# A change to a kernel

A Trainium2 kernel in raw Bass. Each change is traced through the code before it is run; then its result is given, and at the end why.

## The inputs

From the reference program:

~~~python
D_MODEL = 1024
BATCH = 1
SEQ = 256
DEPTH = 2
CHUNK = 64
N_MEM = 256
NORM_EPS = 1e-6
NEG_BIG = -1e30
GATE_CLIP = 60.0
MIX_WIDTH = D_MODEL
POOL_WIDTH = MIX_WIDTH // 2
POOL_WINDOWS = (2, 4, 8, 16)
POOL_GROUPS = len(POOL_WINDOWS)
POOL_GROUP_DIM = POOL_WIDTH // POOL_GROUPS
REC_WIDTH = MIX_WIDTH - POOL_WIDTH
REC_EXPAND = 128
REC_HEADS = REC_WIDTH // REC_EXPAND
REC_HEAD_DIM = REC_WIDTH // REC_HEADS
ATT_HEADS = 16
ATT_HEAD_DIM = MIX_WIDTH // ATT_HEADS
BAND_CHUNKS = 8
BAND = (BAND_CHUNKS + 1) * CHUNK
REL_CLIP = 256
MEM_HEADS = 4
MEM_HEAD_DIM = D_MODEL // MEM_HEADS
FF_DIM = 4 * D_MODEL
N_EVEN = (DEPTH + 1) // 2
N_ODD = DEPTH // 2
N_A_LAYERS = DEPTH // 2
N_B_LAYERS = DEPTH - N_A_LAYERS
HEAD_DIM = 64
SB_HEADS = D_MODEL // HEAD_DIM
SWA_Q_HEADS = D_MODEL // HEAD_DIM
SWA_KV_HEADS = 4
SWA_GROUP = SWA_Q_HEADS // SWA_KV_HEADS
WINDOW = 128
Q_BLOCK = 128
D_FF = 2816
ROPE_THETA = 10000.0
RMS_EPS = 1e-6
FFN_RES_SCALE = 0.5
def setup_inputs(seed=0):
    out = dict(first_inputs(seed))
    for name, value in second_inputs(seed + 1).items():
        if name != "x":
            out[name + "_2"] = value
    return out
def setup_inputs(seed=0):
    import zlib
    import numpy as np
    out = dict(_drawn_inputs(seed))
    spreads = {}
    factors = {'rec_out_gain': 2.774,
     'rel_bias': 4.163,
     'ffn1_norm_2': 8.0,
     'mix_norm_2': 8.0,
     'ffn2_norm_2': 8.0,
     'kv_norm_2': 8.0,
     'swa_sinks_2': 200.0,
     'final_norm_2': 23.749}
    for name, (base, spread) in spreads.items():
        noise = np.random.default_rng([zlib.crc32(name.encode()), seed]).standard_normal(out[name].shape)
        drawn = base * np.exp(spread * noise) if base else spread * noise
        out[name] = __import__('jax').numpy.asarray(drawn.astype(out[name].dtype))
    for name, factor in factors.items():
        out[name] = (out[name] * factor).astype(out[name].dtype)
    return out
~~~

## The kernel

This version passes the check below. Parts that the changes do not touch are left out, as marked.

~~~python
from contextlib import ExitStack
import numpy as np
import concourse.bass as bass
from concourse import mybir
P = 128
S = 256
TB = S // P
D = 1024
KT = D // P
CH = 256
RAW = 3
RING = 3
# ... lines 13 to 19 left out
LEVELS = (64, 32, 16, 8, 4, 2, 1)
# ... lines 21 to 36 left out
def constants():
# ... lines 38 to 43 left out
    for m in LEVELS:
# ... lines 45 to 65 left out
    for b in range(TB):
        qq = q[b][:, None]
        kk = tok[None, :]
        seen = slice(0, (b + 1) * P)
# ... lines 70 to 89 left out
def build(nc, a, out):
# ... lines 91 to 100 left out
    def sem(name):
        return ctx.enter_context(nc.semaphore(name))
    with ctx:
# ... lines 104 to 110 left out
        at_h, at_l, mem_h, mem_l = (t[:, :, i, :] for t in (at_hl, mem_hl) for i in range(2))
        hid_h = sb("hid_h", [P, 3, 2 * S], f32r)
        hid_l = sb("hid_l", [P, 3, 2 * S], f32r)
# ... lines 114 to 121 left out
        Y = ctx.enter_context(nc.psum_tensor("Y", [P, 4, 512], f32))
# ... lines 123 to 129 left out
        def tiles(ap, n):
            return ap.rearrange("p (a b) -> p a b", a=n)
        room(0, 0)
        u_t, f_t, v_t, g_t = (tiles(room(TB * 512), TB) for _ in range(4))
        q_d, k_d = (tiles(room(4 * S), 4) for _ in range(2))
        fall = [room(4 * S) for _ in range(2)]
# ... lines 136 to 138 left out
        span_c = room(len(LEVELS) * P)
        pair_c = room(len(LEVELS) * P)
        after_c = room(P)
        upto_c = room(P)
# ... lines 143 to 148 left out
        flat = "p a b -> p (a b)"
        pool_c = [both[0].rearrange(flat), fall[0]]
        pooled = both[1]
        mem_x = tiles(arena[:, 4 * TB * 512:4 * TB * 512 + TB * D], TB)
        exp_f = k_d.rearrange(flat)
        soft_f = fall[1]
# ... lines 155 to 189 left out
        up_used = sem("up_used")
        y_ready = sem("y_ready")
        squared = sem("squared")
        guessed = sem("guessed")
        x_ready = sem("x_ready")
        xn_ready = sem("xn_ready")
        xt_ready = sem("xt_ready")
        at_hi = sem("at_hi")
        at_lo = sem("at_lo")
        first_gain_in, first_ones_set, first_gain_ready = sem("first_gain_in"), sem("first_ones_set"), sem("first_gain_ready")
        half_in = [sem(f"half_in{i}") for i in range(HALVED)]
        half_hi, half_lo = sem("half_hi"), sem("half_lo")
        gains_in = [sem(f"gains_in{i}") for i in range(2)]
        gate_summed, up_summed = sem("gate_summed"), sem("up_summed")
        front_ready, front_turned, front_hi = sem("front_ready"), sem("front_turned"), sem("front_hi")
        hid_hi = sem("hid_hi")
        hid_lo = sem("hid_lo")
        act_seq = sem("act_seq")
        dve_seq = sem("dve_seq")
        tokens_in = [sem(f"tokens_in{b}") for b in range(TB)]
# ... lines 210 to 215 stand in the diff
        bias_in = [sem(f"bias_in{i}") for i in range(2)]
        lb_shifted, lb_exp = sem("lb_shifted"), sem("lb_exp")
        clipped, gates_exp, lb_scaled = sem("clipped"), sem("gates_exp"), sem("lb_scaled")
        gates_ln, keys_ready, decays_ready = sem("gates_ln"), sem("keys_ready"), sem("decays_ready")
        keys_shared, keys_exp = sem("keys_shared"), sem("keys_exp")
        keys_turned, keys_copied = sem("keys_turned"), sem("keys_copied")
        gated = sem("gated")
        pool_ready, pool_copied = sem("pool_ready"), sem("pool_copied")
        mix_ready, mix_hi, mix_lo = sem("mix_ready"), sem("mix_hi"), sem("mix_lo")
        level_sum, level_exp, level_both = sem("level_sum"), sem("level_exp"), sem("level_both")
        level_score, level_used = sem("level_score"), sem("level_used")
        rec_ready, rec_squared, rec_meaned = sem("rec_ready"), sem("rec_squared"), sem("rec_meaned")
        rec_guessed, rec_normed, rec_turned = sem("rec_guessed"), sem("rec_normed"), sem("rec_turned")
        rec_hi, rec_lo = sem("rec_hi"), sem("rec_lo")
        scores_ready = sem("scores_ready")
        scores_scaled = sem("scores_scaled")
        scores_max = sem("scores_max")
        probs_ready = sem("probs_ready")
        probs_scaled = sem("probs_scaled")
        probs_turned = sem("probs_turned")
# ... lines 236 to 256 left out
        def wide_col(name, l, c):
            part, first = c % 2 * 512, c // 2 * 512
            return weight(name, l)[part:part + 512, first:first + 512].rearrange("(k p) n -> p k n", p=P)
# ... lines 260 to 266 left out
        def by_parts(name):
            return [(name, 0, 4 * "qkv".index(part[0]) + int(part[1]), "N" if part[0] == "v" else "T", "at") for part in PARTS]
# ... lines 269 to 282 left out
        even_to = [wide(g_t, 0), wide(g_t, 1), None, f_t, None, u_t, halves(q_d, 0), halves(q_d, 1), None, v_t]
        qkv_to = [wide(vt, int(part[1])) if part[0] == "v" else halves(qT if part[0] == "q" else kT, int(part[1])) for part in PARTS]
# ... lines 285 to 341 left out
        before, so_far = [], dict(norm=0, rms=0, xn=0, turned=0, x=0, y=0, chunk=0, copied=0, hid=0,
                                  hid_hi=0, up=0, head=0, ctx=0, rot=0, front=0, summed=0)
        for s in net:
            before.append((s, Counts(**so_far)))
            for k, v in counts(s).items():
                so_far[k] += v
        N_CHUNKS = so_far["chunk"]
        REL_TURNS, GLU_TURNS = (N_REL - 2) // 3, (N_GLU - 2) // 2
        gain_done = []
        for s, at in before:
            if s[0] in ("post", "meanwhile"):
                gain_done.append((x_ready, at.x + TB))
            if s[0] in ("norm", "even_cols", "meanwhile"):
                gain_done.append((xn_ready, at.xn + TB))
        def behind_post(at):
            return Counts(at.norm + 1, at.rms + 1, at.xn, at.turned, at.x + 2, at.y, at.chunk, at.copied, at.hid,
                          at.hid_hi, at.up, at.head, at.ctx, at.rot, at.front, at.summed)
        SEEN_BLOCKS = ((0, P), (P, SEEN))
        def backwards(ap):
            return ap.rearrange("p (a b) -> p a b", b=P)[:, :, ::-1]
        def stick_bank(h):
            return C[:, h % 4, :]
        def halves_of(pair):
# ... lines 365 to 370 stand in the diff
        def part_bank(i):
            return Y[:, i % 2, :]
        def att_bank(p):
            return Y[:, 2 + p % 2, 0:S] if p < 5 else C[:, (p - 5) % 2, 0:S]
        def ctx_bank(kind, i):
            if kind == "mem":
                return Y[:, i, :] if i < 2 else C[:, i - 2, :]
        block = ctx.enter_context(nc.Block())
        @block.sync
        def _(sp):
            def load(src, slot, at, first=False):
                if not first:
                    sp.wait_ge(lo_split, at - RAW + 1)
                sp.dma_start(raw[:, slot, :].rearrange("p (k n) -> p k n", k=src.shape[1]), src) \
                    .then_inc(loaded[slot], 16)
            def load_halves(src, n):
                to = raw[:, n, :].rearrange("p (k n) -> p k n", k=KT)
                sp.dma_start(to[:, 0:4, :], src[:, 0:4, :]).then_inc(half_in[n], 16)
                sp.dma_start(to[:, 4:8, :], src[:, 4:8, :]).then_inc(loaded[n], 16)
            sp.dma_start(first_row, gain_rows[0][None, :]).then_inc(first_gain_in, 16)
# ... lines 391 to 441 left out
        def _(pool):
# ... lines 443 to 454 left out
            for s, at in before:
# ... lines 456 to 462 left out
                if s[0] == "even_cols":
# ... lines 464 to 468 left out
                    for to, src in ((og, a["rec_out_gain"][0].partition_broadcast(P)),
                                    (pool_w, a["pool_w"][0].rearrange("g c d -> c g d")),
                                    (pscale, a["pool_scale_by_group"]), (after_c, a["after"]), (upto_c, a["upto"]),
                                    (span_c, a["span"]), (pair_c, a["pair"])):
                        pool.dma_start(to, src).then_inc(even_in, 16)
# ... lines 474 to 482 left out
                elif s[0] == "att" and s[1] == "band":
# ... lines 484 to 486 left out
                    table = a["rel_reversed"]
                    def load_bias(p):
# ... lines 489 to 492 left out
                        for q, keys in ((0, S), (64, 192)):
                            src = bass.AP(table.tensor, first + q, [[1, 64], [2 * REL + 1, 2], [1, keys]])
# ... lines 495 to 514 left out
        def _(act):
# ... lines 516 to 522 left out
            def hi(n, t=None):
# ... lines 524 to 529 left out
                nc.scalar.activation(w_hi[:, n % RING, :], raw[:, n % RAW, :], ACT.Copy).then_inc(hi_split, 1)
            def hi_front(n):
                act.wait_ge(half_in[n], 16)
                nc.scalar.activation(w_hi[:, n, 0:1024], raw[:, n, 0:1024], ACT.Copy).then_inc(half_hi, 1)
            def hi_back(n):
                act.wait_ge(loaded[n], 16)
                nc.scalar.activation(w_hi[:, n, 1024:2048], raw[:, n, 1024:2048], ACT.Copy).then_inc(hi_split, 1)
            def guess(src, b, at, shift=0):
# ... lines 538 to 543 left out
                nc.scalar.activation(stat[:, 2, j:j + 1], stat[:, 1, j:j + 1], ACT.Exp, scale=-0.5).then_inc(guessed, 1)
# ... lines 545 to 555 left out
            def norm_hi(to, at, banks, blocks=range(TB)):
                for b in blocks:
                    for h in range(2):
                        act.wait_ge(xt_ready, at.turned + 2 * b + h + 1)
                        nc.scalar.activation((mem_h if to == "mem" else at_h)[:, 4 * h:4 * h + 4, b * P:(b + 1) * P],
                                             tiles(banks[:, 2 * b + h, :], 4), ACT.Copy).then_inc(at_hi, 1)
# ... lines 562 to 584 left out
            def norm(to, at, double, behind_rows):
                norm_guess(to, at, behind_rows)
                if double:
                    act.wait_ge(kdup_ready, 1)
                    nc.scalar.activation(kdup, C[:, 2:4, :].rearrange("p a (b c) -> p (a b) c", b=2), ACT.Copy) \
# ... lines 590 to 606 left out
            def copied(i, specs, to, at):
                if specs[i][3] == "W":
                    if to[i] is not None:
                        first = (i - 1) % 4
                        act.wait_ge(chunk_done, at.chunk + i + 1)
                        nc.scalar.activation(to[i], C[:, first:first + 2, :], ACT.Copy).then_inc(cols_copied, 2)
                    return
                act.wait_ge(chunk_done, at.chunk + i + 1)
                f = ACT.Silu if specs is even_cols and i < 2 else ACT.Copy
                src = Y[:, 2, :] if specs is even_cols and i == 0 else C[:, i % 4, :]
                nc.scalar.activation(to[i], tiles(src, 2), f).then_inc(cols_copied, 1)
            def part_copied(i, kind, at):
                act.wait_ge(chunk_done, at.chunk + i + 1)
                to, src, size = qkv_to[i], tiles(part_bank(i), 2), 64 ** -0.5 if PARTS[i][0] == "q" else 1.0
                if kind == "band" and PARTS[i][0] == "q":
                    to, src = backwards(to.rearrange(flat)), tiles(part_bank(i), 4)
                nc.scalar.activation(to, src, ACT.Copy, scale=size).then_inc(cols_copied, 1)
# ... lines 624 to 640 left out
            def kv_cols_(to, at):
                for i in range(2):
# ... lines 643 to 646 left out
                    nc.scalar.activation(to[i], tiles(Y[:, 3 * i, :], 2), ACT.Copy).then_inc(cols_copied, 1)
# ... lines 648 to 650 left out
            def front_out(at):
                act.wait_ge(front_turned, at.front + 1)
                return nc.scalar.activation(hid_h[:, 0, :], Y[:, 2, :], ACT.Copy)
            def relu_ff(at, same):
                n = at.chunk
                def units(j, t=None):
# ... lines 657 to 661 left out
                    nc.scalar.activation(hid_h[:, j % 3, :], relu[j % 3], ACT.Square).then_inc(hid_hi, 1)
# ... lines 663 to 671 left out
                def two(j, t=None):
# ... lines 673 to 675 left out
                with nc.scalar.Fori(0, REL_TURNS, 2) as t:
                    for j in range(1, 7):
                        two(j, t)
                for j in range(1 + 3 * REL_TURNS, N_REL - 1):
                    two(j)
# ... lines 681 to 704 left out
            def contexts(i, at, kind):
# ... lines 706 to 709 left out
                if kind == "mem":
                    nc.scalar.activation(at_h[:, 2 * i:2 * i + 2, :], tiles(ctx_bank(kind, i), 2), ACT.Copy).then_inc(ctx_hi, 1)
                elif kind == "band":
                    nc.scalar.activation(tiles(att_pair(0, i), 2), backwards(att_bank(i)), ACT.Copy).then_inc(ctx_hi, 1)
                else:
                    nc.scalar.activation(att_pair(0, i), att_bank(i), ACT.Copy).then_inc(ctx_hi, 1)
            def softmax(heads, at):
                h0 = at.head
                for i in range(heads + 4):
                    if i < heads:
# ... lines 720 to 722 left out
                        for b in range(TB):
                            j = 2 * i + b
                            last = nc.scalar.activation(pr[i % 3][:, b * S:(b + 1) * S], C[:, i % 2, b * S:(b + 1) * S], ACT.Exp,
                                                        bias=a_stat[:, 0, j:j + 1], scale=0.0625, accum_out=a_stat[:, 1, j:j + 1])
                        last.then_inc(probs_ready, 1)
                    if 2 <= i < heads + 2:
# ... lines 729 to 732 left out
                        nc.scalar.activation(pT[k % 2], C[:, 2 + k % 2, :], ACT.Copy).then_inc(probs_copied, 1)
                    if i >= 3 and i - 3 < heads:
                        contexts(i - 3, at, "mem")
            def exps(kind, p, at):
# ... lines 737 to 741 left out
                for h in (2 * p, 2 * p + 1):
                    for b, (first, end) in enumerate(SEEN_BLOCKS):
                        j = 2 * h + b
                        last = nc.scalar.activation(pair_pr[p % 3][:, h % 2, first:end], seen[h % 4][:, first:end], ACT.Exp,
                                                    bias=a_stat[:, 0, j:j + 1], accum_out=a_stat[:, 1, j:j + 1])
                    if kind == "swa" and h % 2 == 1:
                        last = nc.scalar.activation(a_stat[:, 3, 4 * p:4 * p + 4], a_stat[:, 3, 4 * p:4 * p + 4], ACT.Exp)
                    last.then_inc(probs_ready, 1)
            def swa(to, at):
                n = at.chunk
                def query(c):
                    act.wait_ge(chunk_done, n + c + 1)
                    nc.scalar.activation(to[c], tiles(part_bank(c), 2), ACT.Copy).then_inc(cols_copied, 1)
# ... lines 755 to 781 left out
            def softplus(p):
                for h in (2 * p, 2 * p + 1):
                    act.wait_ge(folded, h + 1)
                    nc.scalar.activation(band_sc[h % 4], band_sc[h % 4], ACT.Exp, scale=-1.0).then_inc(fold_exp, 1)
# ... lines 786 to 788 left out
            def weights(p):
                for h in (2 * p, 2 * p + 1):
# ... lines 791 to 793 left out
                    nc.scalar.activation(head_pT[h % 4], stick_bank(h)[:, 0:SEEN], ACT.Exp).then_inc(weights_ready, 1)
# ... lines 795 to 804 left out
                    if j - 1 in SCORES_BEHIND:
                        if kind == "band":
                            exps("band", SCORES_BEHIND[j - 1], at)
                        else:
                            softplus(SCORES_BEHIND[j - 1])
                    hi(at.chunk + j + AHEAD)
            def even_cols_(specs, to, at):
                f = f_t.rearrange(flat)
                for i in range(len(specs)):
                    hi(at.chunk + i + AHEAD)
                    copied(i, specs, to, at)
                    if i == 1:
                        exp_and_ln()
                        act.wait_ge(lb_shifted, 1)
                        nc.scalar.activation(not_lb, lb, ACT.Exp).then_inc(lb_exp, 1)
                        norm_guess("mem", at)
                    elif i == 4:
                        norm_hi("mem", at, Y)
                        act.wait_ge(clipped, 1)
                        again(nc.scalar.activation(soft_f, f, ACT.Abs))
                        again(nc.scalar.activation(soft_f, soft_f, ACT.Exp, scale=-1.0))
# ... lines 826 to 831 stand in the diff
                        act.wait_ge(pool_ready, 1)
                        nc.scalar.activation(pooled, Y[:, 2:4, :].rearrange("p a (b c) -> p (a b) c", b=2), ACT.Copy) \
                            .then_inc(pool_copied, 1)
                    elif i == 8:
                        act.wait_ge(lb_scaled, 1)
                        nc.scalar.activation(xn[:, 0, :], xn[:, 0, :], ACT.Ln, bias=1.0).then_inc(gates_ln, 1)
                        act.wait_ge(keys_turned, 1)
                        for b in range(TB):
                            last = nc.scalar.activation(k_d[:, :, b * P:(b + 1) * P], tiles(Y[:, b, :], 4), ACT.Copy)
                        last.then_inc(keys_copied, 1)
                        act.wait_ge(mix_ready, 1)
                        for g in range(4):
                            last = nc.scalar.activation(hid_pairs[0][:, g, :], Y[:, 2 + g // 2, g % 2 * S:(g % 2 + 1) * S], ACT.Copy,
# ... lines 845 to 856 stand in the diff
                last.then_inc(rec_squared, 1)
                act.wait_ge(rec_meaned, 1)
                again(nc.scalar.activation(h_stat[:, 1, :], h_stat[:, 0, :], ACT.Ln, bias=eps[:, 0:1], scale=1.0 / P))
                nc.scalar.activation(h_stat[:, 2, :], h_stat[:, 1, :], ACT.Exp, scale=-0.5).then_inc(rec_guessed, 1)
                hi(at.chunk + AHEAD)
                for b in range(TB):
                    act.wait_ge(rec_turned, b + 1)
                    nc.scalar.activation(at_h[:, 4:8, b * P:(b + 1) * P], tiles(C[:, b, :], 4), ACT.Copy).then_inc(rec_hi, 1)
                hi(at.chunk + 1 + AHEAD)
            act.wait_ge(setup, 1)
            exp_and_ln()
            for i, (s, at) in enumerate(before):
                behind = net[i - 2 if net[i - 1][0] == "add" else i - 1][0] in ("rows", "att", "swa", "relu_ff", "swiglu")
                if s == ("norm", "same") or s[0] == "post" and net[i + 1] == ("norm", "ahead"):
                    continue
                elif s == ("norm", "ahead") and net[i - 1][0] == "post":
                    post_ahead(before[i - 1][1], at)
                elif s == ("norm", "ahead"):
                    add_ahead(at)
                elif s[0] == "norm":
# ... lines 877 to 903 left out
        def _(dve):
# ... lines 905 to 910 left out
            def lo(n, t=None):
# ... lines 912 to 914 left out
                V.tensor_tensor(w_lo[:, n % RING, :], raw[:, n % RAW, :], w_hi[:, n % RING, :].bitcast(f32),
                                ALU.subtract).then_inc(lo_split, 1)
            def lo_front(n):
                dve.wait_ge(half_hi, n + 1)
                V.tensor_tensor(w_lo[:, n, 0:1024], raw[:, n, 0:1024], w_hi[:, n, 0:1024].bitcast(f32),
                                ALU.subtract).then_inc(half_lo, 1)
            def lo_back(n):
                dve.wait_ge(hi_split, n + 1)
                V.tensor_tensor(w_lo[:, n, 1024:2048], raw[:, n, 1024:2048], w_hi[:, n, 1024:2048].bitcast(f32),
                                ALU.subtract).then_inc(lo_split, 1)
# ... lines 925 to 929 left out
            def rms(b, at, shift):
                j = 2 * at.rms + b
                guess, v4, part, r = (stat[:, k, j:j + 1] for k in (2, 3, 4, 6))
                dve.wait_ge(guessed, j + 1 + shift)
                again(V.scalar_tensor_tensor(part, guess, v4, guess, ALU.mult, ALU.mult))
                again(V.scalar_tensor_tensor(r, part, 3.0, guess, ALU.add, ALU.mult))
            def scaled(src, b, at, same=False, shift=0):
# ... lines 937 to 941 left out
                if at.norm == 0:
                    dve.wait_ge(first_gain_ready, 1)
                    return V.scalar_tensor_tensor(xn[:, b, :], src, stat[:, 6, j:j + 1], Y[:, 0:2, :].rearrange(flat), ALU.mult, ALU.mult)
# ... lines 945 to 950 left out
            def norm_lo(to, at, banks, blocks=range(TB), some=range(2)):
                h, l = (mem_h, mem_l) if to == "mem" else (at_h, at_l)
                for b in blocks:
                    for k in some:
                        dve.wait_ge(at_hi, at.turned + 2 * b + k + 1)
                        part = (slice(None), slice(4 * k, 4 * k + 4), slice(b * P, (b + 1) * P))
                        V.tensor_tensor(l[part], tiles(banks[:, 2 * b + k, :], 4), h[part].bitcast(f32),
                                        ALU.subtract).then_inc(at_lo, 1)
# ... lines 959 to 974 left out
            def post_scale(b, at, shift=0):
                again(scaled(Y[:, 2 * b:2 * b + 2, :].rearrange(flat), b, at, shift=shift))
# ... lines 977 to 1011 left out
            def add(factor, at, blocks=range(TB)):
                for b in blocks:
# ... lines 1014 to 1017 left out
                    V.scalar_tensor_tensor(x[:, b, :], Y[:, 2 * b:2 * b + 2, :].rearrange(flat), factor, x[:, b, :],
# ... lines 1019 to 1022 left out
            def front_out(at, turned_hi, count):
                dve.wait_ge(turned_hi, count)
                V.tensor_tensor(hid_l[:, 0, :], Y[:, 2, :], hid_h[:, 0, :].bitcast(f32), ALU.subtract).then_inc(hid_lo, 1)
            def relu_ff(at):
                n = at.chunk
                def units(j, t=None):
# ... lines 1029 to 1031 left out
                    V.tensor_tensor(hid_l[:, j % 3, :], full[j % 3], hid_h[:, j % 3, :].bitcast(f32),
                                    ALU.subtract).then_inc(hid_lo, 1)
# ... lines 1034 to 1038 left out
                def two(j, t=None):
# ... lines 1040 to 1042 left out
                with nc.vector.Fori(0, REL_TURNS, 2) as t:
                    for j in range(1, 7):
                        two(j, t)
                for j in range(1 + 3 * REL_TURNS, N_REL - 1):
                    two(j)
            def swiglu(at):
                n = at.chunk
                def units(j, t=None):
# ... lines 1051 to 1057 left out
                    V.tensor_tensor(hid_h[:, j % 2, :], up, relu[j % 2], ALU.mult).then_inc(up_used, 1)
                    dve.wait_ge(up_used, step(2, at.up + j))
                    V.tensor_tensor(hid_l[:, j % 2, :], full[j % 2], hid_h[:, j % 2, :].bitcast(f32),
                                    ALU.subtract).then_inc(hid_lo, 1)
# ... lines 1062 to 1087 left out
            def contexts(i, at, kind):
                dve.wait_ge(ctx_hi, at.ctx + i + 1)
                if kind == "mem":
                    V.tensor_tensor(at_l[:, 2 * i:2 * i + 2, :], tiles(ctx_bank(kind, i), 2),
                                    at_h[:, 2 * i:2 * i + 2, :].bitcast(f32), ALU.subtract).then_inc(ctx_lo, 1)
                elif kind == "band":
                    V.tensor_tensor(tiles(att_pair(1, i), 2), backwards(att_bank(i)), tiles(att_pair(0, i).bitcast(f32), 2),
                                    ALU.subtract).then_inc(ctx_lo, 1)
                else:
                    V.tensor_tensor(att_pair(1, i), att_bank(i), att_pair(0, i).bitcast(f32), ALU.subtract).then_inc(ctx_lo, 1)
            def softmax(heads, at):
                h0 = at.head
                for i in range(heads + 5):
                    if i < heads:
                        two = slice(2 * i, 2 * i + 2)
# ... lines 1103 to 1105 left out
                        V.reduce_max(a_stat[:, 4, two], tiles(C[:, i % 2, :], 2), X).then_inc(scores_scaled, 1)
                        dve.wait_ge(scores_scaled, h0 + i + 1)
                        V.tensor_scalar(a_stat[:, 0, two], a_stat[:, 4, two], -0.0625, None, ALU.mult).then_inc(scores_max, 1)
                    if 1 <= i <= heads:
                        k = i - 1
                        two = slice(2 * k, 2 * k + 2)
                        dve.wait_ge(probs_ready, h0 + k + 1)
                        again(V.reciprocal(a_stat[:, 2, two], a_stat[:, 1, two]))
# ... lines 1114 to 1119 left out
            def maxima(kind, p, at, bank):
                h0 = at.head
                seen = band_sc if kind == "band" else swa_sc
                four = slice(4 * p, 4 * p + 4)
                if kind == "band":
                    dve.wait_ge(bias_in[p % 2], 32 * (p // 2 + 1))
                for h in (2 * p, 2 * p + 1):
# ... lines 1127 to 1129 left out
                    for b, (first, end) in enumerate(SEEN_BLOCKS):
# ... lines 1131 to 1134 left out
                        ins = V.tensor_tensor_reduce(
                            out=seen[h % 4][:, first:end], in0=bank(h)[:, first:end], in1=added, scale=size,
# ... lines 1137 to 1146 left out
            def shares(kind, p, at):
                four = slice(4 * p, 4 * p + 4)
# ... lines 1149 to 1158 left out
            def swa(at):
                n, bank = at.chunk, lambda h: C[:, h % 2, :]
# ... lines 1161 to 1164 left out
                maxima("swa", 0, at, bank)
                maxima("swa", 1, at, bank)
# ... lines 1167 to 1169 left out
                maxima("swa", 2, at, bank)
                lo(n + 4)
                probs_out(0, at)
                maxima("swa", 3, at, bank)
# ... lines 1174 to 1179 left out
                maxima("swa", 4, at, bank)
# ... lines 1181 to 1184 left out
                maxima("swa", 5, at, bank)
                contexts(2, at, "swa")
                probs_out(3, at)
                maxima("swa", 6, at, bank)
# ... lines 1189 to 1191 left out
                maxima("swa", 7, at, bank)
# ... lines 1193 to 1238 left out
            def rope_(t, c, done, bank=None):
                turned_to = Y[:, c if bank is None else bank, :]
# ... lines 1241 to 1256 left out
            def even_cols_(n, at):
                f = f_t.rearrange(flat)
                by_block = lambda t: t[:, None, :].broadcast_to([P, TB, 512])
                for i in range(n):
                    lo(at.chunk + i + AHEAD)
                    if i == 0:
                        dve.wait_ge(lb_in, 16)
                        V.tensor_tensor(lb, lb, lb, ALU.subtract).then_inc(lb_shifted, 1)
# ... lines 1265 to 1269 left out
                    elif i == 3:
# ... lines 1271 to 1273 left out
                        again(V.tensor_tensor(lb, not_lb, not_lb, ALU.subtract))
# ... lines 1275 to 1277 left out
                        norm_lo("mem", at, Y)
                    elif i == 5:
                        dve.wait_ge(even_in, 16 * 7)
                        by_head = g_t.rearrange("p b (h d) -> p (b h) d", h=4)
                        V.tensor_tensor(by_head, by_head, og[:, None, :].broadcast_to([P, 8, P]), ALU.mult).then_inc(gated, 1)
                    elif i == 6:
                        dve.wait_ge(gates_exp, 1)
                        again(V.scalar_tensor_tensor(soft_f, f, 0.0, soft_f, ALU.min, ALU.subtract))
                        V.tensor_tensor(key, soft_f, f, ALU.subtract).then_inc(keys_shared, 1)
                    elif i == 7:
                        V.tensor_tensor(tiles(xn[:, 0, :], 2), tiles(exp_f, 2), by_block(lb), ALU.mult).then_inc(lb_scaled, 1)
                        dve.wait_ge(keys_exp, 1)
                        V.tensor_tensor(tiles(key, 2), tiles(key, 2), by_block(not_lb), ALU.mult).then_inc(keys_ready, 1)
                    elif i == 8:
                        dve.wait_ge(gates_ln, 1)
                        dve.wait_ge(keys_shared, 1)
                        V.tensor_tensor(f, soft_f, xn[:, 0, :], ALU.add).then_inc(decays_ready, 1)
                        dve.wait_ge(mix_hi, 1)
                        for g in range(4):
                            last = V.scalar_tensor_tensor(hid_pairs[1][:, g, :], Y[:, 2 + g // 2, g % 2 * S:(g % 2 + 1) * S],
                                                          pscale[:, g:g + 1], hid_pairs[0][:, g, :].bitcast(f32),
# ... lines 1299 to 1304 stand in the diff
                        if l >= 2:
                            dve.wait_ge(level_score, l)
                        m = P if l == 0 else LEVELS[l - 1]
                        by_half = lambda t, k: t.rearrange(flat).rearrange("p (j two m) -> p j two m", two=2, m=m)[:, :, k, :]
                        decay = tiles(fall[l % 2], 4)
                        V.tensor_tensor(by_half(both[l % 2], 0), by_half(k_d, 0), by_half(decay, 0), ALU.mult)
                        V.tensor_tensor(by_half(both[l % 2], 1), by_half(q_d, 1), by_half(decay, 1), ALU.mult).then_inc(level_both, 1)
                    if l == 0:
                        dve.wait_ge(level_score, 1)
                        dve.wait_ge(ident_in, 16)
                        for b in range(TB):
                            last = V.tensor_tensor(score[b], tiles(C[:, b, :], 4), ident[:, None, :].broadcast_to([P, 4, P]), ALU.mult)
                        last.then_inc(level_used, 1)
                    if l >= 1:
                        dve.wait_ge(level_score, l + 1)
                        bank = 2 * (l % 2)
                        if l == 1:
                            V.tensor_copy(score[2], tiles(C[:, bank, :], 4)).then_inc(level_used, 1)
                        else:
                            pairs = pair_c[:, (l - 2) * P:(l - 1) * P].bitcast(i32)[:, None, :].broadcast_to([P, 4, P])
                            dve.wait_ge(level_used, l)
                            for b in range(TB):
                                last = V.copy_predicated(score[b], pairs, tiles(C[:, bank + b, :], 4))
# ... lines 1328 to 1340 left out
                for b in range(TB):
                    dve.wait_ge(rec_hi, b + 1)
                    part = (slice(None), slice(4, 8), slice(b * P, (b + 1) * P))
                    V.tensor_tensor(at_l[part], tiles(C[:, b, :], 4), at_h[part].bitcast(f32), ALU.subtract).then_inc(rec_lo, 1)
# ... lines 1345 to 1385 left out
        def _(pe):
            mm = nc.tensor.matmul
            def split_ready(n, t=None):
                pe.wait_ge(lo_split, n + 1 if t is None else t * 6 + (n + 1))
            def front_part(n, h, l, b, to, split, passes=(0, 2, 1)):
                wh, wl = (w[:, n % RING, :].rearrange("p (k c) -> p k c", k=KT) for w in (w_hi, w_lo))
                part = slice(b * P, (b + 1) * P)
                for j in passes:
# ... lines 1394 to 1397 left out
                    for k in range(KT):
# ... lines 1399 to 1401 left out
                        last = mm(to[:, b * S:(b + 1) * S], still[:, k, part], moving[:, k, :],
                                  start=j == 0 and k == 0, stop=j == (2 if len(passes) == 3 and passes[2] == 2 else 1) and k == KT - 1)
                return last
            def front_one(n, to, at, banks, whole=False):
                front_part(n, at_h, at_l, 0, to, at.turned - 4, range(3) if whole else (0, 2))
# ... lines 1407 to 1409 left out
                if not whole:
                    front_part(n, at_h, at_l, 0, to, at.turned - 4, (1,))
                front_part(n, at_h, at_l, 1, to, at.turned - 4).then_inc(chunk_done, 1)
# ... lines 1413 to 1419 left out
            def pair_chunk(n, hl, pair, t=None, some=range(2)):
                split_ready(n, t)
                wh, wl = (w[:, n % RING, :].rearrange("p (k c) -> p k c", k=KT) for w in (w_hi, w_lo))
                for i in some:
                    part = slice(i * P, (i + 1) * P)
                    to = C[:, 2 * pair + i, :]
                    for k in range(KT):
                        mm(tiles(to, 2), wh[:, k, part], hl[:, k, :, :], start=k == 0, stop=False)
                        last = mm(to[:, S:2 * S], wl[:, k, part], hl[:, k, 0, :], start=False, stop=k == KT - 1)
                if 1 in some:
                    last.then_inc(chunk_done, 1)
            def col_chunk(n, kind, h, l, bank, t=None, split=None, some=range(2)):
# ... lines 1432 to 1435 left out
                for i in some:
                    part = slice(i * P, (i + 1) * P)
                    to = bank[:, i * S:(i + 1) * S]
                    if kind == "T":
                        passes = [((wh[:, k, part], h[:, k, :]), (wh[:, k, part], l[:, k, :]), (wl[:, k, part], h[:, k, :]))
                                  for k in range(KT)]
                    else:
                        passes = [((h[:, k, part], wh[:, k, :]), (h[:, k, part], wl[:, k, :]), (l[:, k, part], wh[:, k, :]))
# ... lines 1444 to 1447 left out
                    for step, (k, j) in enumerate(order):
                        if split is not None and step % 4 == 0 and (kind == "N" or i == 0) and step // KT != 1:
                            pe.wait_ge(at_hi if step < KT else at_lo, split + (2 * i if kind == "N" else 2) + k // 4 + 1)
                        last = mm(to, *passes[k][j], start=step == 0, stop=step == 3 * KT - 1)
                if 1 in some:
                    last.then_inc(chunk_done, 1)
            def wide_chunk(n, h, l, banks, part):
                split_ready(n)
                wh, wl = (w[:, n % RING, :].rearrange("p (k c) -> p k c", k=4) for w in (w_hi, w_lo))
                for b in range(TB):
                    for k in range(4):
                        tokens = (slice(None), 4 * part + k, slice(b * P, (b + 1) * P))
                        for still, moving, j in ((h, wh, 0), (h, wl, 1), (l, wh, 2)):
                            last = mm(banks[:, b, :], still[tokens], moving[:, k, :],
                                      start=part == 0 and k == 0 and j == 0, stop=part == 1 and k == 3 and j == 2)
                last.then_inc(chunk_done, 1)
            def col_halves(n, bank, at=None):
                wh, wl = (w[:, n, :].rearrange("p (k c) -> p k c", k=KT) for w in (w_hi, w_lo))
                for i in range(2):
                    part = slice(i * P, (i + 1) * P)
                    for step, (half, j) in enumerate(((0, 0), (1, 0), (0, 2), (0, 1), (1, 2), (1, 1))):
# ... lines 1469 to 1474 left out
                        for k in range(4 * half, 4 * half + 4):
                            still, moving = ((at_h, wh), (at_h, wl), (at_l, wh))[j]
                            last = mm(bank[:, i * S:(i + 1) * S], still[:, k, part], moving[:, k, :],
                                      start=step == 0 and k == 0, stop=step == 5 and k == KT - 1)
                last.then_inc(chunk_done, 1)
            def row_chunk(n, h, l, first, end, t=None, blocks=range(TB), parts=range(2)):
                split_ready(n, t)
                wh, wl = (w[:, n % RING, :].rearrange("p (k c) -> p k c", k=2) for w in (w_hi, w_lo))
                for b in blocks:
                    for k in parts:
                        part = slice(b * P, (b + 1) * P)
                        for still, moving, j in ((h[k], wh, 0), (h[k], wl, 1), (l[k], wh, 2)):
                            for half in range(2):
                                last = mm(Y[:, 2 * b + half, :], still[:, part], moving[:, k, half * 512:(half + 1) * 512],
# ... lines 1489 to 1493 left out
            def cols(specs, at, some=None):
                for i in range(len(specs)) if some is None else some:
                    kind, src = specs[i][3:]
                    h, l = (mem_h, mem_l) if src == "mem" else (at_h, at_l)
# ... lines 1498 to 1515 left out
            def rows(at, some, of=None):
                def chunk(r, blocks=range(TB)):
                    h, l = hid_pairs if of is None and r < 2 else (at_h, at_l)
# ... lines 1519 to 1543 left out
            def stay_warm(n):
                for _ in range(n):
                    mm(C[:, 3, :], zeros[:, 0:P], zeros[:], start=True, stop=True)
            def hidden(slot):
                return [[t[:, slot, k * S:(k + 1) * S] for k in range(2)] for t in (hid_h, hid_l)]
# ... lines 1549 to 1576 left out
            def swiglu(at, same):
                n = at.chunk
                h, l = (mem_h, mem_l) if same else (at_h, at_l)
# ... lines 1580 to 1624 left out
            def softmax(heads, at):
                h0 = at.head
                pe.wait_ge(cols_copied, at.copied)
                for i in range(heads + 3):
                    if i < heads:
                        if i >= 2:
                            pe.wait_ge(probs_ready, h0 + i - 1)
                        for b in range(TB):
                            for k in range(2):
                                last = mm(C[:, i % 2, b * S:(b + 1) * S], qT[:, 2 * i + k, b * P:(b + 1) * P],
# ... lines 1635 to 1644 left out
                    if i >= 3:
                        k = i - 3
                        pe.wait_ge(probs_copied, h0 + k + 1)
                        for half in range(2):
                            for kb in range(2):
                                first = k * S + half * P
                                last = mm(ctx_bank("mem", k)[:, half * S:(half + 1) * S], vt[:, kb, first:first + P],
# ... lines 1652 to 1654 left out
            def scores(kind, p, at, bank):
                for b, (first, end) in enumerate(SEEN_BLOCKS):
                    for h in (2 * p, 2 * p + 1):
                        keys = half_of(kT, h) if kind == "band" else kdup[64 * (h % 2):64 * (h % 2) + 64, h // 4, :]
                        last = mm(bank(h)[:, first:end], half_of(qT, h)[:, b * P:(b + 1) * P], keys[:, 0:end - first],
# ... lines 1660 to 1671 left out
            def context(p, to, value, used):
                for kb in range(2):
                    for h in (2 * p, 2 * p + 1):
                        last = mm(to[64 * (h % 2):64 * (h % 2) + 64, kb * P:S], vt[:, kb, value(h) * 64:value(h) * 64 + 64],
# ... lines 1676 to 1678 left out
            def swa(at):
                n = at.chunk
                def query(c, half):
                    if c >= 2 and half == 0:
                        pe.wait_ge(rotated, at.rot + c - 1)
                    col_chunk(n + c, "T", at_h, at_l, part_bank(c), split=at.turned - 4 if c == 0 else None, some=[half])
# ... lines 1685 to 1752 left out
            def stick_scores(p):
                if p >= 2:
                    pe.wait_ge(weights_ready, 2 * p - 2)
                for kb in range(2):
                    for h in (2 * p, 2 * p + 1):
                        last = mm(stick_bank(h)[:, kb * S:S + kb * P], half_of(kT, h)[:, kb * P:(kb + 1) * P],
# ... lines 1759 to 1761 left out
            def suffixes(p):
                for h in (2 * p, 2 * p + 1):
# ... lines 1764 to 1767 left out
                    mm(to[:, 0:SEEN], suffix_c, keep, start=False, stop=False, skip_group_check=True)
                    mm(to[:, P:S], minus_c, keep[:, S:SEEN], start=False, stop=False, skip_group_check=True)
                    mm(tiles(to[:, 0:SEEN], 3)[:, 0:3:2, :], ident_b[:], unseen_b[:, None, :].broadcast_to([P, 2, P]),
                       start=False, stop=True, skip_group_check=True).then_inc(suffix_ready, 1)
            def att(kind, specs, at):
# ... lines 1773 to 1777 left out
                for j in range(14):
                    if j < 12:
# ... lines 1780 to 1783 left out
                        else:
                            col_chunk(n + j, specs[j][3], at_h, at_l, part_bank(j), split=at.turned - 4 if j == 0 else None)
# ... lines 1786 to 1815 left out
            def rope_(t, c, bank):
                mm(Y[:, bank, :], turn_c, halves(t, c), start=True, stop=True).then_inc(turned, 1)
# ... lines 1818 to 1821 left out
            def kv_cols_(at):
                n = at.chunk
                front_one(n, Y[:, 0, :], at, C)
                col_chunk(n + 1, "T", at_h, at_l, Y[:, 3, :], some=[0])
                norm(at, C)
                col_chunk(n + 1, "T", at_h, at_l, Y[:, 3, :], some=[1])
            def double(at):
                pe.wait_ge(rotated, at.rot)
                for h in range(4):
                    last = mm(C[:, 2 + h // 2, h % 2 * S:(h % 2 + 1) * S], low_c if h % 2 == 0 else high_c, kT[:, h // 2, :],
                              start=True, stop=True)
                last.then_inc(kdup_ready, 1)
            def even_cols_(specs, at):
                for i in range(len(specs)):
# ... lines 1836 to 1839 left out
                    elif i == 6:
                        pe.wait_ge(at_lo, at.turned + 4)
                        pe.wait_ge(pool_in, 32)
                        pe.wait_ge(cols_copied, at.copied + 6)
                        for g in range(4):
                            for b in range(TB):
                                table = pool_c[g // 2][:, (g % 2 * 2 + b) * S:(g % 2 * 2 + b + 1) * S]
                                last = mm(Y[:, 2 + g // 2, g % 2 * S:(g % 2 + 1) * S], u_t[:, b, g * P:(g + 1) * P], table,
                                          start=b == 0, stop=b == 1)
                        last.then_inc(pool_ready, 1)
                    elif i == 8:
                        pe.wait_ge(keys_ready, 1)
                        for b in range(TB):
                            for h in range(4):
                                last = nc.tensor.transpose(Y[:, b, h * P:(h + 1) * P], tiles(key, 8)[:, 4 * b + h, :], ident[:])
                        last.then_inc(keys_turned, 1)
                        pe.wait_ge(pool_copied, 1)
                        pe.wait_ge(even_in, 16 * 7)
                        for g in range(4):
                            last = mm(Y[:, 2 + g // 2, g % 2 * S:(g % 2 + 1) * S], pool_w[:, g, :], pooled[:, g, :],
                                      start=True, stop=True)
                        last.then_inc(mix_ready, 1)
# ... lines 1862 to 1878 stand in the diff
                        pe.wait_ge(cols_copied, at.copied)
                        for b in range(TB):
                            part = slice(b * P, (b + 1) * P)
                            for h in range(4):
                                last = mm(C[:, b, h * P:(h + 1) * P], k_d[:, h, part], q_d[:, h, part], start=True, stop=True)
                        last.then_inc(level_score, 1)
                    if l >= 1:
                        pe.wait_ge(level_both, l)
                        if l >= 2:
                            pe.wait_ge(level_used, l - 1)
                        qk = both[(l - 1) % 2]
                        bank = 2 * (l % 2)
                        for b in range(1 if l == 1 else TB):
                            for h in range(4):
                                keys = qk[:, h, 0:P] if l == 1 else qk[:, h, b * P:(b + 1) * P]
                                queries = qk[:, h, P:S] if l == 1 else keys
                                last = mm(C[:, bank + b, h * P:(h + 1) * P], keys, queries, start=True, stop=True)
                        last.then_inc(level_score, 1)
                pe.wait_ge(level_used, 2 + len(LEVELS))
                pe.wait_ge(level_exp, 1 + len(LEVELS))
                for b in range(TB):
                    for h in range(4):
                        head = slice(h * P, (h + 1) * P)
                        if b == 1:
                            mm(C[:, 2 + b, head], score[2][:, h, :], v_t[:, 0, head], start=True, stop=False)
                        last = mm(C[:, 2 + b, head], score[b][:, h, :], v_t[:, b, head], start=b == 0, stop=True)
# ... lines 1905 to 1913 left out
            for (s, at), last, after in zip(before, [None] + net, net[1:] + [None]):
                if s[0] == "norm" and s[1] not in ("out", "same"):
                    if last is None:
                        pe.wait_ge(first_ones_set, 1)
                        pe.wait_ge(first_gain_in, 16)
                        for k in range(2):
                            gained = mm(Y[:, k, :], first_ones, first_row[:, k * 512:(k + 1) * 512], start=True, stop=True)
# ... lines 1921 to 1961 left out
    data = {k: np.ascontiguousarray(v) for k, v in inputs.items() if k not in ("rel_bias", "pool_scale")}
# ... lines 1963 to 1972 left out
~~~

## The check

Each version is built for the chip and then run in the instruction-level simulator with its race detector on. The run must end, and the outputs must be finite and agree with the reference within bounds. A version can fail by a data race, a semaphore race, a deadlock, NaN or inf, wrong values, a read of memory that it has not written, or a refusal by the build. The simulator fills memory that was never written with NaN and refuses most reads of bytes that still belong to an earlier tile. The race detector takes semaphore waits and drains, with what follows from them, as order. Queue order serves between TensorE's matmuls and transposes, except in the row-tile case below; on another engine it does not order a compute instruction's write after an earlier compute instruction's read, whatever the distance. It also counts as data races, when nothing orders them, two engines on one PSUM bank and 32-partition quadrant, reads included; two matmuls from different row tiles of one tiling mode into one bank and quadrant; and two Pool instructions in which different Q7 cores both read or both write the same 16 partitions, the cores being counted from each operand's start partition. A wait on an engine's compute instruction covers its earlier compute instructions. Most reads of SBUF or PSUM bytes last written under another tensor's name are refused, padding included.

## Change 1, to the kernel above

~~~diff
--- before.py
+++ after.py
@@ -210,6 +210,7 @@
         mem_in, ident_in = sem("mem_in"), sem("ident_in")
         setup = sem("setup")
         out_done = sem("out_done")
+        span_rounded, decays_hi, decays_lo = sem("span_rounded"), sem("decays_hi"), sem("decays_lo")
         lb_in, even_in, pool_in = sem("lb_in"), sem("even_in"), sem("pool_in")
         stick_in, swa_in = sem("stick_in"), sem("swa_in")
         bias_masked, shares_ready = sem("bias_masked"), sem("shares_ready")
@@ -365,6 +366,7 @@
             return C[:, 2 * pair:2 * pair + 2, :].rearrange("p i (a n) -> p i n a", a=2)
         def front_bank(same):
             return C[:, 3, :] if same else Y[:, 0, :]
+        f_h, f_l = (t[:, 0:4, :] for t in (at_h, at_l))
         hid_pairs = [t.rearrange("p a (b c) -> p (a b) c", c=S) for t in (hid_h, hid_l)]
         def att_pair(k, i):
             return hid_pairs[k][:, i, :] if i < 6 else (at_h, at_l)[k][:, i, :]
@@ -826,6 +828,10 @@
                     elif i == 5:
                         nc.scalar.activation(soft_f, soft_f, ACT.Ln, bias=1.0)
                         nc.scalar.activation(exp_f, f, ACT.Exp, scale=-1.0).then_inc(gates_exp, 1)
+                    elif i == 6:
+                        act.wait_ge(even_in, 16 * 7)
+                        nc.scalar.activation(hid_h[:, 2, :], span_c[:, 0:4 * P], ACT.Copy)
+                        nc.scalar.activation(hid_l[:, 2, 0:2 * P], span_c[:, 4 * P:6 * P], ACT.Copy).then_inc(span_rounded, 1)
                     elif i == 7:
                         act.wait_ge(keys_shared, 1)
                         nc.scalar.activation(key, key, ACT.Exp).then_inc(keys_exp, 1)
@@ -845,12 +851,18 @@
                                                         scale=pscale[:, g:g + 1])
                         last.then_inc(mix_hi, 1)
             def even(at):
+                act.wait_ge(decays_ready, 1)
+                nc.scalar.activation(f_h, tiles(f_t.rearrange(flat), 4), ACT.Copy).then_inc(decays_hi, 1)
                 for l in range(1 + len(LEVELS)):
                     act.wait_ge(level_sum, l + 1)
                     if l >= 2:
                         act.wait_ge(level_both, l - 1)
                     bank = 2 * (l % 2)
-                    nc.scalar.activation(tiles(fall[l % 2], 2), Y[:, bank:bank + 2, :], ACT.Exp).then_inc(level_exp, 1)
+                    to, sums = tiles(fall[l % 2], 2), Y[:, bank:bank + 2, :]
+                    if 1 <= l <= 6:
+                        to = fall[l % 2].rearrange("p (h b t) -> p h b t", h=4, b=TB)
+                        sums = Y[:, :, :].rearrange("p h (b two t) -> p h b two t", b=TB, two=2)[:, :, :, (l - 1) % 2, :]
+                    nc.scalar.activation(to, sums, ACT.Exp).then_inc(level_exp, 1)
                 act.wait_ge(rec_ready, 1)
                 for b in range(TB):
                     last = nc.scalar.activation(xn[:, b, 512:1024], C[:, 2 + b, :], ACT.Square)
@@ -1299,6 +1311,8 @@
                                                           ALU.mult, ALU.subtract)
                         last.then_inc(mix_lo, 1)
             def even(at):
+                dve.wait_ge(decays_hi, 1)
+                V.tensor_tensor(f_l, tiles(f_t.rearrange(flat), 4), f_h.bitcast(f32), ALU.subtract).then_inc(decays_lo, 1)
                 for l in range(2 + len(LEVELS)):
                     if l < 1 + len(LEVELS):
                         dve.wait_ge(level_exp, l + 1)
@@ -1862,17 +1876,32 @@
             def even(at):
                 pe.wait_ge(decays_ready, 1)
                 pe.wait_ge(keys_copied, 1)
+                def two_sums(l):
+                    pe.wait_ge(level_exp, l)
+                    for h in range(4):
+                        for b in range(TB):
+                            part = (slice(None), 2 * b + h // 2, slice(h % 2 * P, (h % 2 + 1) * P))
+                            to = Y[:, h, b * S:(b + 1) * S]
+                            tables = (hid_h, hid_l)[l // 5][:, 2, l // 3 % 2 * S:l // 3 % 2 * S + S]
+                            mm(to, f_h[part], tables, start=True, stop=False)
+                            last = mm(to, f_l[part], tables, start=False, stop=True)
+                    last.then_inc(level_sum, 2)
                 for l in range(2 + len(LEVELS)):
-                    if l < 1 + len(LEVELS):
-                        if l == 1:
-                            pe.wait_ge(mix_lo, 1)
-                        if l >= 2:
-                            pe.wait_ge(level_exp, l - 1)
+                    if l == 1:
+                        pe.wait_ge(mix_lo, 1)
+                        pe.wait_ge(span_rounded, 1)
+                        pe.wait_ge(decays_lo, 1)
+                    if l in (1, 2, 4):
+                        two_sums((1, 3, 5)[l // 2])
+                    if l in (0, 6):
+                        lev = 0 if l == 0 else 7
+                        if lev == 7:
+                            pe.wait_ge(level_exp, 7)
                         for h in range(4):
                             for b in range(TB):
-                                table = (after_c, upto_c)[b] if l == 0 else span_c[:, (l - 1) * P:l * P]
+                                table = (after_c, upto_c)[b] if lev == 0 else span_c[:, (lev - 1) * P:lev * P]
                                 to = h % 2 * S + b * P
-                                last = mm(Y[:, 2 * (l % 2) + h // 2, to:to + P], f_t[:, b, h * P:(h + 1) * P], table,
+                                last = mm(Y[:, 2 * (lev % 2) + h // 2, to:to + P], f_t[:, b, h * P:(h + 1) * P], table,
                                           start=True, stop=True)
                         last.then_inc(level_sum, 1)
                     if l == 0:
~~~

### Trace

1. The hunks, in the diff's order.
 - Three new semaphores: `span_rounded`, `decays_hi`, `decays_lo`.
 - `f_h, f_l` are views of `at_h`, `at_l`, tiles 0:4, each `[P, 4, 256]`.
 - ACT, `even_cols_` i == 6: copies `span_c[:, 0:512]` into `hid_h[:, 2, :]` and `span_c[:, 512:768]` into `hid_l[:, 2, 0:256]`, then increments `span_rounded`.
 - ACT `even`: copies `f_t` to `f_h` (`decays_hi`); for levels 1 to 6 the Exp reads strided halves of all four Y banks.
 - DVE `even`: writes `f_l` as the remainder (`decays_lo`).
 - PE `even`: levels 1 to 6 are made in pairs by `two_sums`, with `level_sum` raised by 2; levels 0 and 7 stay single.

2. The `level_sum` count. Level 0 gives 1; `two_sums(1)` gives 3, `(3)` gives 5, `(5)` gives 7, and level 7 gives 8. ACT waits `level_sum, l + 1`: 1, 2, ..., 8. Does a jump by 2 release ACT early? Both halves of a pair are complete when `last` completes, since matmuls complete in order on TensorE. The count is right.

3. Which levels are called? `if l in (1, 2, 4): two_sums((1, 3, 5)[l // 2])`: 1//2 = 0 gives 1, 2//2 = 1 gives 3, 4//2 = 2 gives 5. All six middle levels are covered.

4. Could PE and ACT block each other?
 - At PE l=2, `pe.wait_ge(level_exp, 3)` needs ACT's l=2 Exp, which needs `level_both` 1, from DVE's l=0 turn. That turn needs no later score.
 - At l=4, `level_exp` 5 needs `level_both` 3, the DVE turn l=2, which waits `level_score` 2; PE gave that at its l=1.
 - At l=6, `level_exp` 7 needs `level_both` 5, DVE turn l=4, which waits `level_score` 4; PE gave that at its l=3.
 No cycle appears.

5. Y reuse. `two_sums(1)` overwrites banks 0 to 3. It waits `level_exp` 1 (ACT's reader of banks 0 and 1) and, at l == 1, `pe.wait_ge(mix_lo, 1)` for DVE's reads of banks 2 and 3, which follow `mix_hi` from ACT. `two_sums(3)` and `(5)` wait until both earlier Exps are done, and level 7 in banks 2 and 3 waits `level_exp` 7. PE and ACT therefore never hold one bank together.

6. Accumulation groups. In bank h, b = 0 runs start then stop on columns 0:256, then b = 1 starts on 256:512. The Trainium skill's PSUM page says a first matmul clears the bits of the whole bank, not the data; the b = 0 group is already complete, so nothing is lost. Output is 256 fp32 columns, inside a bank.

7. Layout of the Exp. For level l, ACT takes `(l - 1) % 2` of the `two` axis: l=1 takes columns 0:128 of each b half, l=2 takes 128:256, l=5 takes 0, l=6 takes 1. The destination `(h b t)` agrees with level 0, where `to = h % 2 * S + b * P` in bank `h // 2` yields the same flat order. The shapes are `[P, 4, 2, 128]` on both sides.

8. Index of `f_h`. `f_t` flat is b*512 + h*128; cut in four tiles of 256 it is tile `2*b + h//2`, column `h%2*128`, exactly `part`. Is `at_h` still in use when ACT overwrites it? ACT's column copies wait `chunk_done` up to i = 9 (`v_t`), after PE's reads of `at_h` and `at_l`. DVE's `f_l` write follows `decays_hi`, hence that wait too. PE reads both after `decays_lo`, which itself follows `decays_hi`.

9. The table slices: which columns does each call read, and who wrote them? The line is `tables = (hid_h, hid_l)[l // 5][:, 2, l // 3 % 2 * S:l // 3 % 2 * S + S]`; `//`, `%` and `*` bind left to right.
 - l=1: 1//5 = 0, `hid_h`; 1//3 = 0, columns 0:256. These are spans of levels 1 and 2, written by ACT.
 - l=3: `hid_h`; 3//3 = 1, columns 256:512. These are spans 3 and 4, written.
 - l=5: 5//5 = 1, `hid_l`; 5//3 = 1, 1 % 2 = 1, columns 256:512 of `hid_l[:, 2, :]`.
 The write is `hid_l[:, 2, 0:2 * P]`, columns 0:256. The third call misses the written half altogether.

10. Does anything else write `hid_l[:, 2, 256:512]` first? `hid_l` is its own tensor of `[P, 3, 512]`. The mix writes `hid_pairs[1][:, g, :]` for g 0 to 3, which are slots 0 and 1. `front_out` writes slot 0. `swiglu` writes `j % 2`. Only `relu_ff` writes `j % 3`, so slot 2 in full. Does a `relu_ff` precede the even layer?

11. The printed lines point to the even layer being first. `copied` takes chunk 0 of `even_cols` from `Y[:, 2, :]`, beside the first norm's gain in `Y[:, 0:2, :]` (`at.norm == 0`) and the turns in C. `col_halves` addresses `w[:, n, :]` without the ring's modulus and serves the chunks loaded in halves at the start of the kernel. The net list is left out, as are the setup instructions, so an early fill of `hid_l` cannot be excluded outright, but no printed line makes one.

12. Consequence. PE at l = 4 streams `hid_l[:, 2, 256:512]`, in which no write is seen: the simulator holds NaN there and the read is of memory never written. Had an earlier `relu_ff` filled it, levels 5 and 6 would get hidden units in place of spans and the values would be wrong. Neither path gives right sums, and no wait alters the index.

13. The remaining places. `span_rounded` follows `even_in` 16 * 7, so `span_c` has landed, and ACT's increment on the second copy covers the first. `level_exp` at the end still reaches 8. Level 7 uses `span_c[:, 6 * P:7 * P]`, within `len(LEVELS) * P`.

14. Weighing. Semaphores, banks and layouts close. The table index of the third pair is wrong on every schedule, and its first effect is a matmul operand read from bytes that nothing printed has written. NaN in the sums would be the downstream form, and stale finite values the less likely alternative. The forecast is a failure by a read of memory never written.

Verdict before the run: it reads memory that it has not written, or goes out of bounds (chance of passing: 3 in 100).

### Result

The version read memory that it had not written, or went out of bounds.

~~~text
RuntimeError: Attempt to read data for sbuf tensor hid_l (id: 14) accessed memory that's uninitialized
~~~

## Trying a fix

Step 9 already finds the fault. The message's uninitialized `hid_l` is the table of `two_sums(5)`: `5 // 3 % 2` gives 1, so columns 256:512 are read, while ACT wrote 0:256. With ACT's writes left where they are, a repair of the index must give halves 0, 1, 0 for `l` = 1, 3, 5.

~~~diff
--- before.py
+++ after.py
@@ -1883,5 +1883,5 @@
                             part = (slice(None), 2 * b + h // 2, slice(h % 2 * P, (h % 2 + 1) * P))
                             to = Y[:, h, b * S:(b + 1) * S]
-                            tables = (hid_h, hid_l)[l // 5][:, 2, l // 3 % 2 * S:l // 3 % 2 * S + S]
+                            tables = (hid_h, hid_l)[l // 5][:, 2, l // 2 % 2 * S:l // 2 % 2 * S + S]
                             mm(to, f_h[part], tables, start=True, stop=False)
                             last = mm(to, f_l[part], tables, start=False, stop=True)
~~~

`l // 2 % 2` gives 0, 1, 0 for the three calls, so each reads the half that ACT filled, under `span_rounded`. No count, wait or space changes. The waits on `level_exp`, `level_both` and `level_score` close without a cycle. What remains is a fault that the stop hid: the rounding of the decay sums in two parts, the strided Exp over four banks, or a left-out user of `at_h`. None is visible, so a pass is likely. Chance of passing: 88 in 100.

The patched version passed the check.

The run confirms the index repair and shows no second fault behind the stop; the patched version was not run on a chip. It cures the fault: `two_sums(5)` now multiplies by spans 5 and 6. It gives up nothing of the change and adds no wait, so the paired sums and the split of the decays stay. No printed line shows another place to mend.

## Why change 1 failed

The rule that decides, a refused read of never-written memory, comes from the check; the wrong half comes from the code. Before the change, each of levels 1 to 6 took its table straight from `span_c[:, (l - 1) * P:l * P]`, which the DMA had filled, so no half of a slot had to be chosen.

On a chip (not run) the wrong index would multiply the decays by whatever those columns hold, so the sums for levels 5 and 6 would be wrong.

The trace in hindsight. The forecast was right, and step 9 decided it. Step 10 is false where it takes `relu_ff` for the only other writer of slot 2: `att_pair(1, i)` is `hid_pairs[1][:, i, :]` for i < 6, so contexts 4 and 5 also write slot 2 of `hid_l`, pair 5 exactly columns 256:512. Step 12 inherits that omission. Step 11 rested on the left-out net and setup lines, inferring that the even layer comes first; the message settles that something read there was still unwritten, and the patched version passes with the index alone changed.

To carry over. When tables are packed into spare halves of existing tensors, compute the index expression for every caller's argument, the last included, and match each column range to its write.
